# A change to a kernel

A Trainium2 kernel in Tile. Each change is traced through the code before it is run; then its result is given, and at the end why.

## The inputs

From the reference program:

~~~python
D_MODEL = 2048
BATCH = 1
SEQ = 512
DEPTH = 1
DEC_BATCH = 1
DEC_SEQ = 64
PAST_LEN = 128
CHUNK = 64
MIX_W = D_MODEL
ATT_W = MIX_W // 2
SSM_W = MIX_W // 4
POOL_W = MIX_W - ATT_W - SSM_W
N_HEADS = 16
HEAD_DIM = ATT_W // N_HEADS
N_PREV_CHUNKS = 8
PREV_ROWS = N_PREV_CHUNKS * CHUNK
BAND_ROWS = PREV_ROWS + CHUNK
REL_CLIP = 256
SSM_GC = 16
SSM_GROUPS = SSM_W // SSM_GC
SSM_STATE = 64
DT_MIN = 1e-3
DT_MAX = 1e-1
POOL_WINDOWS = (2, 4, 8, 16)
POOL_GROUP_W = POOL_W // len(POOL_WINDOWS)
POOL_HIST = max(POOL_WINDOWS) - 1
IN_COLS = 4 * ATT_W + 2 * SSM_W + 2 * POOL_W
IN_SPLITS = (ATT_W, 2 * ATT_W, 3 * ATT_W, 4 * ATT_W, 4 * ATT_W + SSM_W,
             4 * ATT_W + 2 * SSM_W, 4 * ATT_W + 2 * SSM_W + POOL_W)
EPS = 1e-6
NEG_INF = -1e30
kernel_name = 'hymba_streaming_encoder_step'
~~~

The reference program's inputs, by name, type and shape:

~~~text
x_prompt: float32 [1, 512, 2048]
x_sample: float32 [1, 64, 2048]
c_prompt: float32 [1, 2048]
c_sample: float32 [1, 2048]
cache_k: float32 [1, 1, 128, 16, 64]
cache_v: float32 [1, 1, 128, 16, 64]
state_ssm_re: float32 [1, 1, 32, 64]
state_ssm_im: float32 [1, 1, 32, 64]
state_pool: float32 [1, 1, 15, 512]
norm_g: float32 [1, 2048]
w_ada: float32 [1, 2048, 6144]
b_ada: float32 [1, 6144]
w_in: float32 [1, 2048, 6144]
rel_bias: float32 [1, 16, 513]
ssm_a_re: float32 [1, 32, 64]
ssm_a_im: float32 [1, 32, 64]
ssm_log_dt: float32 [1, 32]
ssm_b_re: float32 [1, 32, 64, 16]
ssm_b_im: float32 [1, 32, 64, 16]
ssm_c_re: float32 [1, 32, 16, 64]
ssm_c_im: float32 [1, 32, 16, 64]
ssm_d: float32 [1, 32, 16]
w_glu: float32 [1, 512, 1024]
b_glu: float32 [1, 1024]
w_pool: float32 [1, 4, 128, 128]
pool_scale: float32 [1, 512]
branch_norm_g: float32 [1, 2048]
w_out: float32 [1, 2048, 2048]
final_norm_g: float32 [2048]
~~~

## The kernel

This version passes the check below. Parts that the changes do not touch are left out, as marked.

~~~python
import math
from contextlib import ExitStack
import concourse.bass as bass
import concourse.tile as tile
from concourse import mybir
from concourse._compat import with_exitstack
from concourse.masks import make_identity
F32 = mybir.dt.float32
F32R = mybir.dt.float32r
I32 = mybir.dt.int32
AF = mybir.ActivationFunctionType
ALU = mybir.AluOpType
PSUM = bass.MemoryType.PSUM
D = 2048
NP = 512
NS = 64
# ... lines 17 to 22 stand in the diff
EXTW = 639
PW = 15 + NP + 15 + NS
WR = 3
# ... lines 26 to 32 stand in the diff
GT = (15, 11)
DISCN = 3
HELD = 3
LASTORD = (4, 0, 1, 2, 3)
LASTENG = ("PE", "DVE", "Activation")
WARM = 12
WLANE = 0
W1POS = 2
# ... lines 41 to 47 stand in the diff
    nc = tc.nc
    V, A, G, PE, SY = nc.vector, nc.scalar, nc.gpsimd, nc.tensor, nc.sync
    const = ctx.enter_context(tc.tile_pool(name="const", bufs=1))
    ckp = ctx.enter_context(tc.tile_pool(name="ckp", bufs=14))
    wp = ctx.enter_context(tc.tile_pool(name="wp", bufs=3))
    def ck(name, dt=F32, shape=(128, 4, NT)):
        return ckp.tile(list(shape), dt, tag="ck", name=name)
    def mul(o, a, b):
        V.tensor_tensor(o, a, b, op=ALU.mult)
    def add(o, a, b):
        V.tensor_tensor(o, a, b, op=ALU.add)
    def sub(o, a, b):
        V.tensor_tensor(o, a, b, op=ALU.subtract)
    def ts(o, a, s1_, s2_, op0, op1):
        V.tensor_scalar(o, a, s1_, s2_, op0=op0, op1=op1)
    def stt(o, a, s, b, op0, op1):
        V.scalar_tensor_tensor(o, in0=a, scalar=s, in1=b, op0=op0, op1=op1)
    ident = const.tile([128, 128], F32, name="ident")
    make_identity(nc, ident)
    onesr = const.tile([128, 128], F32R, name="onesr")
    V.tensor_scalar(onesr, ident, 0.0, 1.0, op0=ALU.mult, op1=ALU.add)
    ones = onesr.bitcast(F32)
    scT = const.tile([128, KT, 2], F32, name="scT")
    cTt = const.tile([128, KT, 2], F32, name="cTt")
    SY.dma_start(cTt, cT)
    A.activation(scT, cTt, AF.Silu)
    pre = const.tile([128, 1], F32, name="pre")
    A.activation(pre, ones[:, 0:1], AF.Sqrt)
    xc = [ck(f"xc{c}") for c in range(4)]
    for n in range(8):
        SY.dma_start(xc[n // 2][:, 2 * (n % 2):2 * (n % 2) + 2], xT[n])
    prm = const.tile([128, 4, KT], F32, name="prm")
    SY.dma_start(prm[:, 0], bsh)
    SY.dma_start(prm[:, 1], bsc)
    SY.dma_start(prm[:, 2], ng)
    SY.dma_start(prm[:, 3], gbr)
    ssqa = const.tile([128, NT], F32, name="ssqa")
    def rms_inv(pool, ssq, n, bias, hbias, shape, tag):
        v = pool.tile(shape, F32, tag=tag + "v", name="v")
        s = pool.tile(shape, F32, tag=tag + "s", name="s")
        ts(v, ssq, -0.5 / n, hbias, ALU.mult, ALU.add)
        if bias is None:
            A.activation(s, v, AF.Sqrt, scale=-2.0)
        else:
            A.activation(s, ssq, AF.Sqrt, scale=1.0 / n, bias=bias)
        r = pool.tile(shape, F32, tag=tag + "r", name="r")
        V.reciprocal(r, s)
        mul(s, r, r)
        mul(s, s, v)
# ... lines 97 to 116 stand in the diff
    def w_split():
        n = wstate[1]
# ... lines 119 to 127 stand in the diff
    def w_next(a):
        n = wstate[2]
        wstate[2] += 1
        while wstate[0] < min(n + 1 + WLOAD, len(wsrc)):
            w_load()
        while wstate[1] < min(n + 1 + WAHEAD, len(wsrc)):
            w_split()
        return [t.rearrange("p (a b) -> p a b", a=a) for t in wsplit.pop(n)]
    hh, hl = [], []
    st = ExitStack()
    sp = st.enter_context(tc.tile_pool(name="sp", bufs=4))
    s1 = st.enter_context(tc.tile_pool(name="s1", bufs=2))
    sc = s1.tile([128, KT, 32], F32, name="sc", bufs=1)
# ... lines 141 to 145 left out
    def load_w1(b):
        if b % 3 == 0:
            w3.append(ck("w3", F32, (128, 3, 768)))
        w = w3[-1][:, b % 3]
        SY.dma_start(w, wf1[b])
        w1t[b] = w
    def load_ada(b):
        for half in range(2):
            if b % 3 == 2:
                a = ck("adac", F32, (128, 8, 256))
# ... lines 156 to 168 left out
    V.tensor_reduce(out=eye4, in_=ident.rearrange("p (g t) -> p t g", g=4), op=ALU.add, axis=mybir.AxisListType.X)
    bg = const.tile([128, 8], F32, name="bg")
# ... lines 171 to 191 left out
        V.tensor_scalar(o, r, cf[0], None, op0=ALU.mult)
# ... lines 193 to 225 left out
        V.tensor_scalar(r0, r0, 0.5, None, op0=ALU.mult)
        mul(r2, r0, r0)
        cf = [(-1.0) ** i / math.factorial(2 * i + 1) for i in range(7, -1, -1)]
        V.tensor_scalar(sh, r2, cf[0], None, op0=ALU.mult)
# ... lines 230 to 236 left out
        V.tensor_scalar(ch_, r2, cf[0], None, op0=ALU.mult)
# ... lines 238 to 241 left out
        V.tensor_scalar(ch_, ch_, 1.0, None, op0=ALU.add)
# ... lines 243 to 283 left out
    first = ExitStack()
    first.enter_context(tc.manual_schedule(engines={getattr(mybir.EngineType, e) for e in ORDERED}))
    pas = {}
    def ada_mm(b, half):
        if half == 0:
            pas[b] = mtile("pa")
        pa = pas[b]
        for k in range(8 * half, 8 * half + 8):
            g = k % 4
            PE.matmul(pa[32 * g:32 * g + 32, 0:256], sc[:, k], adat[b, k // 8][:, k % 8], start=(k < 4),
                      stop=(k >= KT - 4))
    def ada_sel(b):
        pa = pas.pop(b)
        S = s1.tile([128, 256], F32, tag="S", name="S", bufs=1)
        A.copy(S, pa[:, 0:256])
        for z in range(2):
            PE.transpose(pa[:, 256 + 128 * z:384 + 128 * z], S[:, 128 * z:128 * z + 128], ident)
        m4 = s1.tile([128, 4], F32, tag="m4", name="m4", bufs=4)
        V.tensor_reduce(out=m4.rearrange("p (z t) -> p z t", z=2), op=ALU.add, axis=mybir.AxisListType.X,
                        in_=pa[:, 256:512].rearrange("p (z g t) -> p z t g", z=2, g=4)[:, :, 0:2])
# ... lines 304 to 308 left out
    acc = [wp.tile([128, NT], F32, tag="wh", name="acc") for _ in range(2)]
    for n in range(16):
        xv = xc[n // 4][:, n % 4]
        if n < 2:
            A.activation(acc[n], xv, AF.Square)
        else:
            sq = wp.tile([128, NT], F32, tag=("wl", "wr")[n % 2], name="sq")
            if n == 15 and 1:
                mul(sq, xv, xv)
            else:
                A.activation(sq, xv, AF.Square)
            if n < 16:
                add(acc[n % 2], acc[n % 2], sq)
# ... lines 322 to 330 stand in the diff
        for n, a in enumerate(acc):
            PE.matmul(pss[:, t:t + 1], a[:, t0:t0 + 128], ones[:, 0:1], start=n == 0, stop=n == len(acc) - 1)
    ada_mm(0, 0)
    ada_mm(0, 1)
    r = rms_inv(s1, pss[:, 0:5], D, None, -0.5 * EPS, [128, 5], "n")
    wsp = {}
    def split_w(b):
        w = w1t.pop(b)
        wh = wp.tile([128, 768], F32R, tag="wh", name="w1h")
        A.copy(wh, w)
        wl = wp.tile([128, 768], F32R, tag="wl", name="w1l")
# ... lines 342 to 365 stand in the diff
        c, i = divmod(b, 4)
        if i == 0:
            hh.append(ck(f"hh{c}", F32R))
            hl.append(ck(f"hl{c}", F32R))
        xv = xc[c][:, i]
        hs = s1.tile([128, 64], F32, tag="hs", name="hs", bufs=3)
        parts = [(0, slice(0, NP)), (1, slice(NP, NT))]
        for t, tk in parts[::-1] if b == 0 else parts:
            stt(xv[:, tk], xv[:, tk], m4[:, 2 + t:3 + t], rstdx[:, tk], ALU.mult, ALU.mult)
            if t:
                V.tensor_scalar(hs, xv[:, NP:NT], m4[:, 1:2], None, op0=ALU.add)
        for t, tk in parts:
            A.activation(hh[c][:, i, tk], xv[:, tk], AF.Identity, bias=m4[:, t:t + 1])
        for t, tk in ((0, slice(0, NP)), (1, slice(NP, NT))):
            stt(hl[c][:, i, tk], xv[:, tk], m4[:, t:t + 1], hh[c][:, i, tk].bitcast(F32), ALU.add, ALU.subtract)
        w, wh, wl = wsp.pop(b)
        blk[b] = w, wh, wl, hs
    def first_tiles(b, fs):
        w, wh, wl, hs = blk[b]
        c, i = divmod(b, 4)
        f0, l0 = b == 0, b == KT - 1
        for f in fs:
            if f < 6:
                wsl = slice(128 * f, 128 * f + 128)
                PE.matmul(f1p[f], wh[:, wsl], hh[c][:, i, 0:NP], start=f0, stop=False)
                PE.matmul(f1p[f], wl[:, wsl], hh[c][:, i, 0:NP], start=False, stop=False)
                PE.matmul(f1p[f], wh[:, wsl], hl[c][:, i, 0:NP], start=False, stop=l0)
# ... lines 393 to 398 left out
    for b in range(KT):
# ... lines 400 to 407 left out
        if b + 1 < KT:
# ... lines 409 to 411 left out
        if b + 1 < KT:
            ada_sel(b + 1)
            modulate(b + 1)
        if b == KT - 2:
# ... lines 416 to 420 left out
        for _ in range(DISCN if b >= 2 else 0):
# ... lines 422 to 424 left out
    for _ in dg_:
        pass
    SS = ck("SS", F32, (128, 384))
    A.copy(SS[:, 0:192], fS[:, 0:192])
    V.tensor_copy(SS[:, 192:384], fS[:, 192:384])
    fT = mtile("fT")
    i2 = ident.rearrange("p (a f t) -> p f a t", a=2, f=2)
    for f in range(6):
# ... lines 433 to 462 stand in the diff
            for _ in g:
                n += 1
                while done < len(units) and done * total < n * len(units):
                    units[done]()
                    done += 1
        while done < len(units):
            units[done]()
            done += 1
# ... lines 471 to 477 stand in the diff
        SY.dma_start(Tb, bass.AP(tensor=ext.tensor, offset=ext.offset + 2 * j * EXTW,
                                 ap=[[1, 128], [EXTW, 2], [1, 512]]))
        G.memset(Tb[0:64, :, 0:64], -1e30)
        Tbs[j] = Tb
    def kv_load(j):
        kv = ck("kv", F32, (128, 2304))
        kf, vf = kv[:, 0:704], kv[:, 704:704 + NT]
        vt = kv[:, 1280:2048].rearrange("p (b d) -> p b d", b=6)
        SY.dma_start(kf[:, NP:NP + 128], ckT[j])
# ... lines 487 to 513 stand in the diff
    def att_units(j):
        kf, vf, vt = kvs[j]
        Q1, Tb = Q1s[j], Tbs[j]
        K, PT, P = {}, [], {}
        def mid():
            K1 = ap1.tile([128, 2, 704], F32R, tag="K1", name="K1")
            K2 = ap1.tile([128, 2, 704], F32R, tag="K2", name="K2")
            K[0], K[1] = K1, K2
            for h in range(2):
                a, o = halves[h]
                A.copy(K1[a, h], kf[a])
                A.copy(K1[o, h], kf[a])
                sub(K2[a, h], kf[a], K1[a, h].bitcast(F32))
# ... lines 527 to 538 stand in the diff
            nk = 128 * (i + 1) if i < 4 else 192
            if i == 0:
                pt = ck("PT", F32, (128, 2304))
                PT.append((pt[:, 0:2048].rearrange("p (k q) -> p k q", k=4),
                           pt[:, 2048:2304].rearrange("p (k q) -> p k q", k=2)))
            p = ap1.tile([128, 512], F32, tag="P", name="P", bufs=4)
            P[h, i] = p
            s4 = ap1.tile([128, 4], F32, tag="s4", name="s4", bufs=4)
            if i < 4:
                q0 = q_col(h, 128 * i)
                qs, k0 = Q1[:, q0:q0 + 128], 0
                parts = [(slice(0, 128), h, 512 - nk)]
            else:
                qs, k0 = Q1[:, NP:NP + 128], NP
                parts = [(slice(0, 64), 0, 256), (slice(64, 128), 1, 320)]
                G.memset(p[:, 192:256], 0.0)
            ps = mtile("sps", (128, len(parts), nk))
            for n, (_, g, _) in enumerate(parts):
                for z in range(2):
                    PE.matmul(ps[:, n], qs, K[z][:, g, k0:k0 + nk], start=(z == 0), stop=(z == 1))
            for n, (r, g, b0) in enumerate(parts):
                V.tensor_tensor_reduce(out=p[r, 0:nk], in0=ps[r, n], in1=Tb[r, g, ::-1][:, b0:b0 + nk], scale=1.0,
# ... lines 561 to 565 left out
        def ptrans(h, i):
# ... lines 567 to 573 left out
            dst = ptp[:, 0:nb, q0:q0 + 128] if i < 4 else pts
# ... lines 575 to 578 left out
        def av():
# ... lines 580 to 585 left out
            for b in range(2):
                for h in range(2):
                    PE.matmul(avs[64 * h:64 * h + 64], vt[:, 4 + b, 64 * h:64 * h + 64],
                              PT[0][1][:, b, 64 * h:64 * h + 64], start=(b == 0), stop=(b == 1), skip_group_check=True)
            if j % 4 == 0:
                y_att.append(ck(f"yatt{j // 4}"))
            y = y_att[j // 4][:, j % 4]
            A.copy(y[:, 0:NP], av_)
            A.copy(y[:, NP:NT], avs)
            if j == 0:
                A.activation(ssqa, y, AF.Square)
            else:
                sq = ap1.tile([128, NT], F32, tag="sq", name="sq")
# ... lines 599 to 601 left out
        units = [mid, vtr]
        for n in range(len(hi) + 3):
# ... lines 604 to 607 left out
                    ptrans(*hi[n - 3])
            units.append(unit)
        units.insert(-1, lambda: None)
        units.append(av)
        return units
    order = ExitStack()
    if MANUAL:
        order.enter_context(tc.manual_schedule(engines={mybir.EngineType.PE}))
# ... lines 616 to 652 stand in the diff
    def branch_rstd(tiles, ssq, width, out):
        v, s = tiles
        for ch in range(2):
            ps = mtile("bps", (128, HC))
            cs = slice(HC * ch, HC * ch + HC)
            PE.matmul(ps, ones, ssq[:, cs], start=True, stop=True)
            ts(v[:, cs], ps, 1.0 / width, EPS, ALU.mult, ALU.add)
        A.activation(s, v, AF.Ln)
        A.activation(out, s, AF.Exp, scale=-0.5)
        mul(s, out, out)
        stt(s, s, -0.5, v, ALU.mult, ALU.mult)
        stt(out, s, 1.5, out, ALU.add, ALU.mult)
    Mo = s5.tile([128, 4, 4, 32], F32, name="Mo")
    G.memset(Mo, 0.0)
    NCH = NT // 4
    U4 = ck("U4", F32, (128, 4, 4, NCH))
    uv = uT.rearrange("p f (j s) -> p f s j", s=4)
    def u4(q):
        for s in range(4):
            (A.copy if s % 2 else V.tensor_copy)(U4[32 * s:32 * s + 32, q], uv[32 * q:32 * q + 32, :, s])
    gT = ck("gT")
    gview = gT.rearrange("p f (j t) -> p f t j", t=4)
    def s5_units(q):
        qs = slice(4 * q, 4 * q + 4)
        t_ = {}
        def op_x():
            ER = ck("ER", F32, (128, 2304))
# ... lines 680 to 688 left out
            bb = [bc[:, z].unsqueeze(2).to_broadcast([128, 4, 4, 32]) for z in range(2)]
# ... lines 690 to 701 left out
        def op_c():
            tA, tB, bc = t_["tA"], t_["tB"], t_["bc"]
            Ct = s5.tile([128, 2, 4, 5, 32], F32, tag="Ct", name="Ct")
            pb = [p_[:, qs].unsqueeze(3).to_broadcast([128, 4, 5, 32]) for p_ in (pwr, pwi)]
# ... lines 706 to 737 left out
        def op_g(fp):
# ... lines 739 to 747 left out
            a_, b_ = tA[:, fs, 0:NCH], tB[:, fs, 0:NCH]
# ... lines 749 to 762 left out
        def op_h():
# ... lines 764 to 767 left out
            for z in range(2):
                A.copy(hfin[:, z, qs], H[:, z, :, 128])
                A.copy(hfin[:, 2 + z, qs], H[:, z, :, NCH])
                A.copy(H[:, z, :, 128], h0[:, z, qs])
                V.memset(H[:, z, :, 0], 0.0)
            t_["H"] = H
        def op_y():
            Ct, H = t_["Ct"], t_["H"]
            for fp in range(2):
                yp = mtile("yp", (128, 2, NCH))
                for f2 in range(2):
                    f = 2 * fp + f2
                    PE.matmul(yp[:, f2], Mo[:, f].rearrange("p t c -> p (t c)"), U4[:, q, f], start=True, stop=False)
                    for z in range(2):
                        PE.matmul(yp[:, f2], Ct[:, z, f, 1:5].rearrange("p t c -> p (t c)"), H[:, z, f, 0:NCH],
                                  start=False, stop=(z == 1))
                for t in range(4):
                    A.activation(gview[32 * q:32 * q + 32, 2 * fp:2 * fp + 2, t], yp[32 * t:32 * t + 32],
                                 AF.Gelu_apprx_tanh)
            if q == 3:
# ... lines 788 to 799 stand in the diff
        branch_rstd([w[:, 0:NT] for w in ptemp()], ssqa, 1024, ssqa)
# ... lines 801 to 807 stand in the diff
    psc = zp.tile([128, 4], F32, name="psc")
# ... lines 809 to 816 stand in the diff
        G.memset(e[:, 0:15], 0.0)
# ... lines 818 to 826 stand in the diff
        src = e
        step = 1
        for i in range(g + 1):
            dst = w_[i % 2]
            lo = 2 * step - 1
            add(dst[:, lo:PW], src[:, lo:PW], src[:, lo - step:PW - step])
            src = dst
            step *= 2
        return lambda: pool_out(g, wn, e, src, w_[(g + 1) % 2], wpl)
    def pool_out(g, wn, e, src, df, wpl):
        y_pool = ypool[0]
        stt(df[:, 0:NP], src[:, 15:527], 1.0 / wn, e[:, 15:527], ALU.mult, ALU.subtract)
        stt(df[:, NP:NT], src[:, 542:606], 1.0 / wn, e[:, 542:606], ALU.mult, ALU.subtract)
        tw = zp.tile([128, 16], F32, tag="tw", name="tw")
        mul(tw[:, 0:wn - 1], src[:, 15:15 + wn - 1], cinv[:, 0:wn - 1])
        sub(df[:, 0:wn - 1], tw[:, 0:wn - 1], e[:, 15:15 + wn - 1])
        return lambda: lambda: pool_mm(g, df, wpl)
    def pool_mm(g, df, wpl):
        y_pool = ypool[0]
        for chn in range(2):
            po = mtile("po", (128, HC))
            cs = slice(HC * chn, HC * chn + HC)
            PE.matmul(po, wpl, df[:, cs], start=True, stop=True)
            A.activation(y_pool[:, g, cs], po, AF.Copy, scale=psc[:, g:g + 1])
        if g == 0:
            A.activation(ssqp, y_pool[:, g], AF.Square)
        else:
            sq = zp.tile([128, NT], F32, tag="e", name="sq3")
            A.activation(sq, y_pool[:, g], AF.Square)
            add(ssqp, ssqp, sq)
        return (lambda: pool_scale) if g == 3 else None
    def pool_scale():
        y_pool = ypool[0]
# ... lines 860 to 868 stand in the diff
        u = s5_units(q)
        units += u[0:2] + late + u[2:-1]
        late = u[-1:]
    units += [lambda: None] * 2 + late
    def split_g():
        a, b = ck("gh", F32R), ck("gl", F32R)
        gg.extend((a, b))
        for f in range(4):
            A.copy(a[:, f], gT[:, f])
            sub(b[:, f], gT[:, f], a[:, f].bitcast(F32))
    gg = []
    units.append(split_g)
    units[2:2] = [att_scale]
    interleave(gens, units, S5_SPREAD)
    gh, gl = gg
    y_ssm = ck("y_ssm")
    ssqs = s5.tile([128, NT], F32, tag="X", name="ssqs")
    for f in range(4):
        wh, wl = w_next(4)
# ... lines 888 to 895 stand in the diff
            for k in range(4):
                for ws, gs, first, last in ((wh, gh, True, False), (wh, gl, False, False), (wl, gh, False, True)):
                    for chn in range(2):
                        PE.matmul(ps[chn], ws[:, k, 128 * part:128 * part + 128],
                                  gs[:, k, HC * chn:HC * chn + HC], start=(k == 0 and first), stop=(k == 3 and last))
# ... lines 901 to 907 stand in the diff
            sq = s5.tile([128, NT], F32, tag="tB", name="sq2")
            A.activation(sq, y_ssm[:, f], AF.Square)
            add(ssqs, ssqs, sq)
    def ssm_scale():
        rstd = s5.tile([128, NT], F32, tag="XT", name="rstd")
        v = s5.tile([128, NT], F32, tag="tA", name="bv")
        s = s5.tile([128, NT], F32, tag="tB", name="bs")
        branch_rstd([v, s], ssqs, 512, rstd)
        for f in range(4):
            stt(y_ssm[:, f], y_ssm[:, f], prm[:, 3, 8 + f:9 + f], rstd, ALU.mult, ALU.mult)
    yh, yl = {}, {}
    def split_y(c, src):
        a, b = ck(f"yh{c}", F32R), ck(f"yl{c}", F32R)
        yh[c], yl[c] = a, b
# ... lines 922 to 936 stand in the diff
            k = 4 * c + i
            A.copy(ysp[k][:, 0:64], src[:, i, NP:NT])
            sub(ysp[k][:, 64:128], src[:, i, NP:NT], ysp[k][:, 0:64].bitcast(F32))
    for c, src in ((0, y_att[0]), (1, y_att[1]), (3, ypool[0]), (2, y_ssm)):
        split_y(c, src)
        split_sample(c, src)
    xo = []
    for t in range(5):
        n = 128 if t < 4 else 64
        x = ck(f"xo{t}", F32, (128, D))
        SY.dma_start(x[0:n], xp[t * 128:t * 128 + n] if t < 4 else xs)
        xo.append(x)
    ssqf = fin.tile([128, 5, 5], F32, name="ssqf", bufs=1)
    gates, accs, gfs, sums, tms = {}, {}, {}, {}, {}
    def gate_units(n):
        def acc_k(kp):
            if kp == 0:
                bgt = fin.tile([128, 512], F32, tag="gf", name="bgt", bufs=1)
                SY.dma_start(bgt, bass.AP(tensor=bgate.tensor, offset=bgate.offset + 512 * n, ap=[[0, 128], [1, 512]]))
                accs[n] = [fin.tile([128, 512], F32, tag=f"acc{t}", name="acc", bufs=1) for t in range(2)] + [bgt]
            a = fin.tile([128, 2, 512], F32, tag="ada2", name="ada2", bufs=ADA2)
            SY.dma_start(a, wada_g[n, :, 2 * kp:2 * kp + 2])
# ... lines 959 to 973 left out
        def bcast(t):
            if t == 0:
                gates[n] = []
            pg = pf.tile([128, 512], F32, tag="f", name="pg2")
# ... lines 978 to 1001 left out
    def out_group(po, held):
        for kk in range(8 - held):
            wh, wl = w_next(2)
# ... lines 1005 to 1032 left out
        V.tensor_reduce(out=s_[0:m, 0:1], in_=ssqf[0:m, t, 0:3], op=ALU.add, axis=mybir.AxisListType.X)
# ... lines 1034 to 1063 left out
    ws = [w_next(2) for _ in range(HELD)]
# ... lines 1065 to 1067 left out
    with tc.manual_schedule(engines={getattr(mybir.EngineType, e) for e in LASTENG}):
        r = {}
        t0 = None
        A.activation(pre, ssqf[:, 0, 0:1], AF.Sqrt)
        for t in LASTORD[:-1]:
# ... lines 1073 to 1085 left out
            t0 = t
        poB = pf.tile([128, 512], F32, tag="f", name="poB")
        for k, i, wh, wl in steps:
            out_steps((tl,), {tl: po[tl][:, hA]}, False, k == KO[15], wh[:, :, hA], wl[:, :, hA], k, i)
        for k, i, wh, wl in steps:
# ... lines 1091 to 1116 left out
def _layout(i):
    import numpy as np
    def f32(a):
        return np.ascontiguousarray(a)
    o = {}
    o["xp"] = f32(i["x_prompt"][0])
    o["xs"] = f32(i["x_sample"][0])
    o["xT"] = f32(np.concatenate([i["x_prompt"][0], i["x_sample"][0]], axis=0).reshape(576, 8, 2, 128).transpose(1, 3, 2, 0))
    c2 = np.concatenate([i["c_prompt"], i["c_sample"]], axis=0)
    o["cT"] = f32(c2.reshape(2, 16, 128).transpose(2, 1, 0))
    wa = i["w_ada"][0].reshape(16, 128, 3, 16, 128)
    o["wada_ss"] = f32(wa[:, :, 0:2].transpose(3, 1, 0, 2, 4).reshape(16, 128, 16, 256))
    o["wada_g"] = f32(i["w_ada"][0][:, 4096:].reshape(16, 128, 4, 512).transpose(2, 1, 0, 3))
    ba = i["b_ada"][0].reshape(3, 16, 128)
    o["bsh"] = f32(ba[0].T)
    o["bsc"] = f32(ba[1].T)
# ... lines 1133 to 1145 stand in the diff
    o["cv"] = f32(i["cache_v"][0, 0].reshape(128, 8, 128))
    def gs(a):
        r = a.reshape((4, 4, 2) + a.shape[1:])
        return np.moveaxis(r, [2, 3, 1, 0], [0, 1, 2, 3])
    o["sprm"] = f32(np.stack([gs(i["ssm_a_re"][0]).reshape(128, 16), gs(i["ssm_a_im"][0]).reshape(128, 16),
                              gs(np.repeat(i["ssm_log_dt"][0][:, None], 64, axis=1)).reshape(128, 16)], axis=1))
    o["sh0"] = f32(np.stack([gs(i["state_ssm_re"][0, 0]).reshape(128, 16),
                             gs(i["state_ssm_im"][0, 0]).reshape(128, 16)], axis=1))
    for n, k in (("sbr", "ssm_b_re"), ("sbi", "ssm_b_im"), ("scr", "ssm_c_re"), ("sci", "ssm_c_im")):
# ... lines 1155 to 1157 left out
        a = gs(a).reshape(2, 64, 16, 16)
        z = np.zeros((2, 64, 16, 2, 16), a.dtype)
        for g2 in range(2):
            z[g2, :, :, g2] = a[g2]
        o[n] = z.reshape(128, 16, 32)
    o["sd"] = f32(i["ssm_d"][0].reshape(4, 4, 32).transpose(0, 2, 1).reshape(128, 4))
    wg = i["w_glu"][0].reshape(4, 128, 2, 4, 128)
    o["wglu"] = f32(wg.transpose(3, 1, 0, 2, 4).reshape(4, 128, 4, 256))
    o["bglu"] = f32(i["b_glu"][0].reshape(8, 128).T)
    o["spool"] = f32(i["state_pool"][0, 0].reshape(15, 4, 128).transpose(2, 1, 0))
    o["wpool"] = f32(i["w_pool"][0])
    o["pscale"] = f32(i["pool_scale"][0].reshape(4, 128).T)
    o["gbr"] = f32(i["branch_norm_g"][0].reshape(16, 128).T)
    ko = list(range(8)) + list(range(12, 16)) + list(range(8, 12))
# ... lines 1172 to 1178 stand in the diff
         ("v_os", (64, 8, 128)), ("ssm_o", (128, 4, 16)), ("pool_o", (128, 2, 4, 15))]
def _build(nc, arrays):
    args = []
    for name in _INS:
        a = arrays[f"in_{name}_dram"]
        args.append(nc.dram_tensor(f"in_{name}_dram", a.shape, mybir.dt.from_np(a.dtype), kind="ExternalInput").ap())
    for n, (name, shape) in enumerate(_OUTS):
        args.append(nc.dram_tensor(f"out_{n}_dram", shape, F32, kind="ExternalOutput").ap())
    with tile.TileContext(nc) as tc:
        kernel_body(tc, *args)
def _unlayout(y_p, y_s, k_o, v_op, v_os, ssm_o, pool_o):
    import numpy as np
    k = k_o.reshape(16, 64, 576).transpose(2, 0, 1)
    s = ssm_o.reshape(2, 64, 4, 4, 4).transpose(2, 4, 3, 0, 1).reshape(4, 32, 64)
    p = pool_o.transpose(1, 3, 2, 0).reshape(2, 15, 512)
    c = np.ascontiguousarray
    return (c(y_p[None]), c(y_s[None]),
            c(k[None, None, 0:512]), c(v_op.reshape(1, 1, 512, 16, 64)), c(s[None, None, 0]), c(s[None, None, 1]),
            c(p[None, None, 0]),
            c(k[None, None, 512:576]), c(v_os.reshape(1, 1, 64, 16, 64)), c(s[None, None, 2]), c(s[None, None, 3]),
            c(p[None, None, 1]))
def kernel(**inputs):
    import concourse.bacc as bacc
    from concourse.bass_utils import run_bass_kernel_spmd
# ... lines 1203 to 1207 left out
~~~

## The check

Each version is built for the chip and then run in the instruction-level simulator with its race detector on. The run must end, and the outputs must be finite and agree with the reference within bounds. A version can fail by a data race, a semaphore race, a deadlock, NaN or inf, wrong values, a read of memory that it has not written, or a refusal by the build. The simulator fills memory that was never written with NaN and refuses most reads of bytes that still belong to an earlier tile. Tile gives a tile its slot at its first write; tiles of one tag take their slots in the order in which the code first writes them, while other ready work may be reordered; a deadlock over slots is found when the kernel is built.

## Change 1, to the kernel above

~~~diff
--- before.py
+++ after.py
@@ -17,6 +17,8 @@
 NT = NP + NS
 KT = D // 128
 HC = NT // 2
+NA = 448
+NB = NT - NA
 NH = 16
 EPS = 1e-6
 MAGIC = 12582912.0
@@ -26,7 +28,11 @@
 WLOAD = 2
 WAHEAD = 2
 ADA2 = 3
-S5_SPREAD = 231
+S5_SPREAD = 320
+ATT_SPREAD = 478
+GROUPS = ([[8 + j, j, 16 + j] for j in range(2, 8)] + [[32, 33], [34, 35]] +
+          [[24 + 2 * g, 25 + 2 * g, 40 + g] for g in range(4)] + [[44, 45], [46, 47]])
+GROUPS_Z = [[36, 37], [38, 39]]
 PRE = 2
 F1CUT = ((6,), (0,), (1, 2, 3, 4, 5))
 MANUAL = 0
@@ -41,7 +47,7 @@
 SPLIT0 = 1
 ORDERED = ("PE", "SP", "DVE", "Activation")
 @with_exitstack
-def kernel_body(ctx, tc, xp, xs, xT, cT, wada_ss, wada_g, bsh, bsc, bgate, ng, wf1, wrest,
+def kernel_body(ctx, tc, xp, xs, xT, cT, wada_ss, wada_g, bsh, bsc, bgate, ng, wf1, wg3, wg2,
                                    ext, ckT, cv, sprm, sbr, sbi, scr, sci, sh0, sd, wglu, bglu,
                                    spool, wpool, pscale, gbr, wout, gfin,
                                    y_p, y_s, k_o, v_op, v_os, ssm_o, pool_o):
@@ -97,20 +103,32 @@
         stt(r, s, 1.5, r, ALU.add, ALU.mult)
         return r
     psctx = ExitStack()
-    pp = psctx.enter_context(tc.tile_pool(name="pp", bufs=2, space=PSUM))
+    pp = psctx.enter_context(tc.tile_pool(name="pp", bufs=4, space=PSUM))
     pm = psctx.enter_context(tc.tile_pool(name="pm", bufs=4, space=PSUM))
     def mtile(name, shape=(128, 512)):
         return pm.tile(list(shape), F32, tag="m", name=name)
-    wsrc = [wrest[r, :, 8 * h:8 * h + 8] for r in range(38) for h in range(2)]
+    def pjtile(name, shape=(128, 512)):
+        return pp.tile(list(shape), F32, tag="pj", name=name)
+    def group_chunks(groups, g3, g2):
+        out = []
+        for g in groups:
+            if len(g) == 3:
+                out += [wg3[g3, :, 2 * n:2 * n + 2] for n in range(8)]
+                g3 += 1
+            else:
+                out += [wg2[g2, :, 4 * n:4 * n + 4] for n in range(4)]
+                g2 += 1
+        return out
+    wsrc = group_chunks(GROUPS, 0, 0)
     wsrc += [wglu[f] for f in range(4)]
-    wsrc += [wrest[r, :, 8 * h:8 * h + 8] for r in range(38, 42) for h in range(2)]
+    wsrc += group_chunks(GROUPS_Z, 10, 4)
     wsrc += [wout[n, kk] for n in range(4) for kk in range(8)]
     wraw, wsplit = {}, {}
     wstate = [0, 0, 0]
     def w_load():
         n = wstate[0]
-        t = wp.tile([128, 1024], F32, tag="wr", name="w", bufs=WR)
         src = wsrc[n]
+        t = wp.tile([128, 1024], F32, tag="wr", name="w", bufs=WR)[:, 0:src.shape[1] * src.shape[2]]
         SY.dma_start(t.rearrange("p (a b) -> p a b", a=src.shape[1]), src)
         wraw[n] = t
         wstate[0] += 1
@@ -119,9 +137,10 @@
         while wstate[0] <= n:
             w_load()
         t = wraw.pop(n)
-        wh = wp.tile([128, 1024], F32R, tag="wh", name="wh")
+        m = t.shape[1]
+        wh = wp.tile([128, 1024], F32R, tag="wh", name="wh")[:, 0:m]
         A.copy(wh, t)
-        wl = wp.tile([128, 1024], F32R, tag="wl", name="wl")
+        wl = wp.tile([128, 1024], F32R, tag="wl", name="wl")[:, 0:m]
         sub(wl, t, wh.bitcast(F32))
         wsplit[n] = (wh, wl)
         wstate[1] += 1
@@ -322,9 +341,9 @@
             else:
                 acc.append(sq)
     V.tensor_scalar(prm[:, 1], prm[:, 1], 1.0, None, op0=ALU.add)
-    warm = pp.tile([128, 2, 512], F32, tag="pj", name="warm")
+    warm = pjtile("warm")
     for n in range(WARM):
-        PE.matmul(warm[:, 0, 0:128], ident, xc[3][:, WLANE, 0:128], start=True, stop=True)
+        PE.matmul(warm[:, 0:128], ident, xc[3][:, WLANE, 0:128], start=True, stop=True)
     pss = mtile("pss", (128, 8))
     for t in range(5):
         t0 = 128 * t if t < 4 else NT - 128
@@ -342,24 +361,20 @@
         sub(wl, w, wh.bitcast(F32))
         wsp[b] = w, wh, wl
     dg = wp.tile([128, 5, 128], F32, tag="wh", name="dg")
-    rb = pp.tile([128, 2, 512], F32, tag="pj", name="rb")
+    rb = [pjtile("rb") for _ in range(2)]
     rstdx = s1.tile([128, NT], F32, tag="rstdx", name="rstdx", bufs=1)
     for t in range(5):
         V.tensor_scalar(dg[:, t], ident, r[:, t:t + 1], None, op0=ALU.mult)
         if t < 4:
-            PE.matmul(rb[:, 0, 128 * t:128 * t + 128], ones, dg[:, t], start=True, stop=True)
+            PE.matmul(rb[0][:, 128 * t:128 * t + 128], ones, dg[:, t], start=True, stop=True)
         else:
-            PE.matmul(rb[:, 1, 0:64], ones, dg[:, t, 64:128], start=True, stop=True)
+            PE.matmul(rb[1][:, 0:64], ones, dg[:, t, 64:128], start=True, stop=True)
     split_w(0)
     ada_sel(0)
-    A.copy(rstdx[:, NP:NT], rb[:, 1, 0:64])
-    A.copy(rstdx[:, 0:NP], rb[:, 0])
-    fA = pp.tile([128, 2, 512], F32, tag="pj", name="fA")
-    fB = pp.tile([128, 2, 512], F32, tag="pj", name="fB")
-    fC = mtile("fC")
-    fD = mtile("fD")
+    A.copy(rstdx[:, NP:NT], rb[1][:, 0:64])
+    A.copy(rstdx[:, 0:NP], rb[0])
+    f1p = [pjtile("f1") for _ in range(4)] + [mtile("f1m") for _ in range(2)]
     fS = mtile("fS", (128, 384))
-    f1p = [fA[:, 0], fA[:, 1], fB[:, 0], fB[:, 1], fC, fD]
     blk = {}
     def modulate(b):
         m4 = m4s.pop(b)
@@ -433,30 +448,60 @@
         PE.matmul(fT[:, 64 * f:64 * f + 64], SS[:, 128 * (f % 3):128 * (f % 3) + 128], i2[:, f // 3], start=True,
                   stop=True)
     st.close()
-    def f1_pieces(f):
-        return [(f1p[f], 0, NP), (fT[:, 64 * f:64 * f + 64], NP, NS)]
+    def f1_piece(f, z):
+        return [(fT[:, 64 * f:64 * f + 64], NP, NS)] if z else [(f1p[f], 0, NP)]
     pend = []
-    def proj_steps(done):
-        ps = pp.tile([128, 2, 512], F32, tag="pj", name="pj")
-        for k in range(KT):
-            if k % 8 == 0:
-                wh, wl = w_next(8)
-            c, i = divmod(k, 4)
-            for ws, hs, first, last in ((wh, hh, True, False), (wh, hl, False, False), (wl, hh, False, True)):
-                for ch in range(2):
-                    PE.matmul(ps[:, ch, 0:HC], ws[:, k % 8], hs[c][:, i, HC * ch:HC * ch + HC],
-                              start=(k == 0 and first), stop=(k == KT - 1 and last))
-            if k == KT - 1:
-                nxt = done(ps)
-                if callable(nxt):
-                    pend.append(nxt)
-            yield
-            if k in (2, 7, 12) and pend:
-                nxt = pend.pop(0)()
-                if callable(nxt):
-                    pend.append(nxt)
-    def pj_pieces(ps):
-        return [(ps[:, 0, 0:HC], 0, HC), (ps[:, 1, 0:NP - HC], HC, NP - HC), (ps[:, 1, NP - HC:HC], NP, NS)]
+    def run_pend():
+        if pend:
+            nxt = pend.pop(0)()
+            if callable(nxt):
+                pend.append(nxt)
+    def proj_group(done, done_b, bs):
+        nf = len(done)
+        kc = 2 if nf == 3 else 4
+        n = 0
+        for ch in range(KT // kc):
+            last = ch == KT // kc - 1
+            wh, wl = w_next(kc)
+            if ch == 0:
+                pa = [pjtile("pj") for _ in range(nf)]
+                pb = pjtile("pjb")
+            parts = list(range(nf)) + [nf]
+            if last:
+                parts = parts[-1:] + parts[:-1]
+            for f in parts:
+                for kk in range(kc):
+                    k = kc * ch + kk
+                    c, i = divmod(k, 4)
+                    f0, l0 = k == 0, k == KT - 1
+                    if f < nf:
+                        wsl = slice(128 * f, 128 * f + 128)
+                        PE.matmul(pa[f][:, 0:NA], wh[:, kk, wsl], hh[c][:, i, 0:NA], start=f0, stop=False)
+                        PE.matmul(pa[f][:, 0:NA], wh[:, kk, wsl], hl[c][:, i, 0:NA], start=False, stop=False)
+                        PE.matmul(pa[f][:, 0:NA], wl[:, kk, wsl], hh[c][:, i, 0:NA], start=False, stop=l0)
+                    else:
+                        o = pb[:, 0:128 * nf]
+                        PE.matmul(o, hh[c][:, i, NA:NT], wh[:, kk], start=f0, stop=False)
+                        PE.matmul(o, hh[c][:, i, NA:NT], wl[:, kk], start=False, stop=False)
+                        PE.matmul(o, hl[c][:, i, NA:NT], wh[:, kk], start=False, stop=l0)
+                    if l0 and f == nf:
+                        b_ = bs()
+                        nt = b_.shape[1] // 128
+                        with tc.high_priority():
+                            A.copy(b_, pb[:, 0:128 * nt])
+                    if l0 and f < nf:
+                        nxt = done[f](pa[f][:, 0:NA])
+                        if callable(nxt):
+                            pend.append(nxt)
+                    if l0 and f == nf - 2:
+                        bt = mtile("bt", (128, nt, 128))
+                        for g in range(nt):
+                            PE.transpose(bt[:, g], b_[:, 128 * g:128 * g + 128], ident)
+                        done_b(bt, pb)
+                    yield
+                    n += 1
+                    if n % 7 == 3:
+                        run_pend()
     def interleave(gens, units, total):
         n, done = 0, 0
         for g in gens:
@@ -471,7 +516,7 @@
     at = ExitStack()
     ap1 = at.enter_context(tc.tile_pool(name="ap1", bufs=1, reuse_waits="tile"))
     y_att = []
-    kvs, Q1s, Tbs = {}, {}, {}
+    kvs, kvt, Q1s, Tbs = {}, {}, {}, {}
     halves = [(slice(0, 64), slice(64, 128)), (slice(64, 128), slice(0, 64))]
     def att_load(j):
         Tb = ap1.tile([128, 2, 512], F32, tag="Tb", name="Tb", bufs=2)
@@ -487,27 +532,38 @@
         SY.dma_start(vt[:, 4], cv[:, j])
         G.memset(vt[64:128, 5], 0.0)
         kvs[j] = (kf, vf, vt)
+        kvt[j] = kv
     def q_col(h, t0):
         return t0 if h == 0 else t0 + 640 if t0 < NP else t0 + 64
     def evac_q(j, pieces):
-        Q1 = ap1.tile([128, 2 * NT], F32R, tag="Q1", name="Q1", bufs=2)
-        Q1s[j] = Q1
+        if j not in Q1s:
+            Q1s[j] = ap1.tile([128, 2 * NT], F32R, tag="Q1", name="Q1", bufs=2)
+        Q1 = Q1s[j]
         for ps, t0, n in pieces:
             for h in range(2):
                 a, o = halves[h]
                 c0 = q_col(h, t0)
-                A.activation(Q1[a, c0:c0 + n], ps[a], AF.Copy, scale=0.125)
-                stt(Q1[o, c0:c0 + n], ps[a], 0.125, Q1[a, c0:c0 + n].bitcast(F32), ALU.mult, ALU.subtract)
+                if h == 0 or t0 + n <= NP or t0 >= NP:
+                    dst = Q1[:, c0:c0 + n]
+                else:
+                    dst = Q1[:, 576:1152].rearrange("p (a b) -> p a b", b=64)[:, 0:9:8]
+                    ps = ps.rearrange("p (a b) -> p a b", a=2)[:, ::-1]
+                A.activation(dst[a], ps[a], AF.Copy, scale=0.125)
+                stt(dst[o], ps[a], 0.125, dst[a].bitcast(F32), ALU.mult, ALU.subtract)
     def evac_k(j, pieces):
         kf = kvs[j][0]
         for ps, t0, n in pieces:
-            o = t0 if t0 < NP else 640
-            A.copy(kf[:, o:o + n], ps)
+            if t0 < NP < t0 + n:
+                A.copy(kvt[j][:, t0:t0 + 384].rearrange("p (a b) -> p a b", a=2)[:, :, 0:64],
+                       ps.rearrange("p (a b) -> p a b", a=2))
+            else:
+                o = t0 if t0 < NP else 640
+                A.copy(kf[:, o:o + n], ps)
+    def store_k(j):
+        kf = kvs[j][0]
         SY.dma_start(k_o[j, :, 0:NP], kf[:, 0:NP])
         SY.dma_start(k_o[j, :, NP:NT], kf[:, 640:704])
     def evac_v(j, pieces):
-        if j not in kvs:
-            kv_load(j)
         vf = kvs[j][1]
         for ps, t0, n in pieces:
             V.tensor_copy(vf[:, t0:t0 + n], ps)
@@ -527,12 +583,19 @@
                 sub(K2[o, h], kf[a], K1[a, h].bitcast(F32))
         def vtr():
             pv = mtile("pv", (128, 4, 128))
-            for i in range(4):
-                PE.transpose(pv[:, i], vf[:, 128 * i:128 * i + 128], ident)
-            pw = mtile("pw", (128, 128))
-            PE.transpose(pw[0:64], vf[:, NP:NT], ident)
-            A.copy(vt[:, 0:4], pv)
-            A.copy(vt[0:64, 5], pw[0:64])
+            if j < 2:
+                for i in range(4):
+                    PE.transpose(pv[:, i], vf[:, 128 * i:128 * i + 128], ident)
+                pw = mtile("pw", (128, 128))
+                PE.transpose(pw[0:64], vf[:, NP:NT], ident)
+                A.copy(vt[:, 0:4], pv)
+                A.copy(vt[0:64, 5], pw[0:64])
+            else:
+                for i in range(4):
+                    n = min(128, NA - 128 * i)
+                    PE.transpose(pv[0:n, i], vf[:, 128 * i:128 * i + n], ident)
+                A.copy(vt[:, 0:3], pv[:, 0:3])
+                A.copy(vt[0:64, 3], pv[0:64, 3])
             SY.dma_start(v_op[:, j].rearrange("(b p) d -> p b d", p=128), vt[:, 0:4])
             SY.dma_start(v_os[:, j], vt[0:64, 5])
         def softmax(h, i):
@@ -616,37 +679,49 @@
     for j in range(2):
         att_load(j)
         kv_load(j)
-    kv_load(2)
     first.close()
-    evac_v(0, f1_pieces(2))
-    evac_k(0, f1_pieces(1))
-    evac_q(0, f1_pieces(0))
-    evac_q(1, f1_pieces(3))
-    evac_k(1, f1_pieces(4))
-    evac_v(2, f1_pieces(5))
-    def proj_v(j):
-        yield from proj_steps(lambda ps: evac_v(j, pj_pieces(ps)))
-    def proj_kq(j):
-        att_load(j)
-        for e in (evac_k, evac_q):
-            yield from proj_steps(lambda ps, e=e: e(j, pj_pieces(ps)))
-    def proj_u(f):
-        yield from proj_steps(lambda ps: evac_u(f, ps))
+    for z in range(2):
+        evac_k(0, f1_piece(0, z))
+        evac_v(0, f1_piece(1, z))
+        evac_q(0, f1_piece(2, z))
+        evac_k(1, f1_piece(3, z))
+        evac_v(1, f1_piece(5, z))
+        evac_q(1, f1_piece(4, z))
+    store_k(0)
+    store_k(1)
+    def group_kqv(j):
+        def b(bt, pb):
+            vt = kvs[j][2]
+            V.tensor_copy(vt[64:128, 3], pb[0:64, 256:384])
+            V.tensor_copy(vt[0:64, 5], pb[64:128, 256:384])
+            evac_k(j, [(bt[:, 0], NA, NB)])
+            store_k(j)
+            evac_q(j, [(bt[:, 1], NA, NB)])
+        return proj_group([lambda ps, e=e: e(j, [(ps, 0, NA)]) for e in (evac_k, evac_q, evac_v)], b,
+                          lambda: (kv_load(j), kvt[j][:, 2048:2304])[1])
     uTs = []
-    def evac_u(f, ps):
-        if f == 0:
-            uTs.append(ck("uT"))
-        A.copy(uTs[0][:, f].rearrange("p (c t) -> p c t", c=2), ps[:, :, 0:HC])
-    interleave([proj_v(1), proj_kq(2), proj_v(3)], att_units(0) + att_units(1), 64)
-    for j in range(2, 7):
-        units = att_units(j)
-        interleave([proj_kq(j + 1), proj_v(j + 2) if j < 6 else proj_u(0)], units, 48)
-    interleave([proj_u(f) for f in range(1, 4)], att_units(7), 48)
+    def group_u(f0):
+        def a(f, ps):
+            if f == 0:
+                uTs.append(ck("uT"))
+            A.copy(uTs[0][:, f, 0:NA], ps)
+        return proj_group([lambda ps, f=f0 + i: a(f, ps) for i in range(2)],
+                          lambda bt, pb: A.copy(uTs[0][:, f0:f0 + 2, NA:NT], bt), lambda: kvt[7][:, 2048:2304])
+    aus = {}
+    def att_unit(j, n):
+        if n == 0:
+            if 1 <= j < NH // 2 - 1:
+                att_load(j + 1)
+            aus[j] = att_units(j)
+            assert len(aus[j]) == 16
+        aus[j][n]()
+    interleave([group_kqv(j) for j in range(2, 8)] + [group_u(0), group_u(2)],
+               [lambda j=j, n=n: att_unit(j, n) for j in range(8) for n in range(16)], ATT_SPREAD)
     uT = uTs[0]
     at.close()
     zs = ExitStack()
     yp_ = ctx.enter_context(tc.tile_pool(name="ysp", bufs=1))
-    ysp0 = yp_.tile([128, 8, 128], F32R, name="ysp0")
+    ysp0 = yp_.tile([128, 4, 128], F32R, name="ysp0")
     zp = zs.enter_context(tc.tile_pool(name="zp", bufs=1, reuse_waits="tile"))
     ss = ExitStack()
     s5 = ss.enter_context(tc.tile_pool(name="s5", bufs=1, reuse_waits="tile"))
@@ -788,12 +863,15 @@
                 SY.dma_start(ssm_o, hfin)
         return [op_x, op_c, op_xt, lambda: op_e(0), lambda: op_e(1), lambda: op_e(2), op_k, lambda: op_g(0),
                 lambda: op_g(1), op_s, op_h, op_y]
-    def gate_z(y, ps):
-        z = zp.tile([128, 2, HC], F32, tag="z", name="z")
+    def z_a(y, ps):
+        z = zp.tile([128, NA], F32, tag="z", name="z")
         with tc.high_priority():
-            A.activation(z, ps[:, :, 0:HC], AF.Silu)
-        yv = y.rearrange("p (c t) -> p c t", c=2)
-        mul(yv, yv, z)
+            A.activation(z, ps, AF.Silu)
+        mul(y[:, 0:NA], y[:, 0:NA], z)
+    def z_b(y, bt, bS):
+        z = bS[:, 0:2 * NB].rearrange("p (f t) -> p f t", f=2)
+        A.activation(z, bt[:, 0:2], AF.Silu)
+        mul(y[:, :, NA:NT], y[:, :, NA:NT], z)
     def ptemp():
         return [zp.tile([128, PW], F32, tag=f"w{z}", name=f"w{z}") for z in range(2)]
     def att_scale():
@@ -801,7 +879,7 @@
     def gate_att(f, ps):
         y = y_att[f // 4][:, f % 4]
         stt(y, y, prm[:, 3, f:f + 1], ssqa, ALU.mult, ALU.mult)
-        gate_z(y, ps)
+        z_a(y, ps)
     cinv = zp.tile([128, 16], F32, name="cinv")
     for t in range(16):
         G.memset(cinv[:, t:t + 1], 1.0 / (t + 1))
@@ -809,8 +887,8 @@
     SY.dma_start(psc, pscale)
     ssqp = zp.tile([128, NT], F32, name="ssqp")
     ypool = []
-    def pool_branch(g, ps):
-        wn = 2 << g
+    es = {}
+    def pool_b(g, bt):
         if g == 0:
             ypool.append(ck("y_pool"))
         e = zp.tile([128, PW], F32, tag="e", name="e")
@@ -818,9 +896,13 @@
         SY.dma_start(e[:, 527:542], spool[:, g])
         wpl = zp.tile([128, 128], F32, tag="wpl", name="wpl")
         SY.dma_start(wpl, wpool[g])
-        for pv_, t0, n in pj_pieces(ps):
-            o = 15 + t0 if t0 < NP else 542
-            A.copy(e[:, o:o + n], pv_)
+        A.copy(e[:, 15 + NA:15 + NP], bt[:, 0:NP - NA])
+        A.copy(e[:, 542:606], bt[:, NP - NA:NB])
+        es[g] = e, wpl
+    def pool_a(g, ps):
+        wn = 2 << g
+        e, wpl = es.pop(g)
+        A.copy(e[:, 15:15 + NA], ps)
         SY.dma_start(pool_o[:, 0, g], e[:, 512:527])
         SY.dma_start(pool_o[:, 1, g], e[:, 591:606])
         w_ = ptemp()
@@ -860,9 +942,26 @@
         branch_rstd([w[:, 0:NT] for w in ptemp()], ssqp, 512, ssqp)
         for f in range(4):
             stt(y_pool[:, f], y_pool[:, f], prm[:, 3, 12 + f:13 + f], ssqp, ALU.mult, ALU.mult)
-    gens = [proj_steps(lambda ps, f=f: gate_att(f, ps)) for f in range(8)]
-    gens += [proj_steps(lambda ps, g=g: pool_branch(g, ps)) for g in range(4)]
-    gens += [proj_steps(lambda ps, f=f: gate_z(ypool[0][:, f], ps)) for f in range(4)]
+    def group_b(bb):
+        t = []
+        def bs(n):
+            t.append(zp.tile([128, 384], F32, tag="bS", name="bS")[:, 0:n])
+            return t[0]
+        return bs, lambda bt, pb: bb(bt, t[0])
+    def group_zp(g):
+        y = y_att[g // 2][:, 2 * (g % 2):2 * (g % 2) + 2]
+        def b(bt, bS):
+            z_b(y, bt, bS)
+            pool_b(g, bt[:, 2])
+        bs, db = group_b(b)
+        return proj_group([lambda ps: gate_att(2 * g, ps), lambda ps: gate_att(2 * g + 1, ps),
+                           lambda ps: pool_a(g, ps)], db, lambda: bs(384))
+    def group_z(y, f0):
+        def a(f, ps):
+            z_a(y()[:, f], ps)
+        bs, db = group_b(lambda bt, bS: z_b(y()[:, f0:f0 + 2], bt, bS))
+        return proj_group([lambda ps, f=f0 + i: a(f, ps) for i in range(2)], db, lambda: bs(256))
+    gens = [group_zp(g) for g in range(4)] + [group_z(lambda: ypool[0], f) for f in (0, 2)]
     units = [lambda: (u4(0), u4(1)), lambda: (u4(2), u4(3))]
     late = []
     for q in range(4):
@@ -888,8 +987,7 @@
         ps2 = {}
         for part in (1, 0):
             if part == 0:
-                pg_ = pp.tile([128, 2, 512], F32, tag="pj", name="pg")
-                ps = [pg_[:, chn, 0:HC] for chn in range(2)]
+                ps = [pjtile("pg", (128, HC)) for chn in range(2)]
             else:
                 ps = [mtile("pgb", (128, HC)) for chn in range(2)]
             ps2[part] = ps
@@ -901,7 +999,8 @@
         sg = s5.tile([128, 2, HC], F32, tag="tA", name="sg")
         for chn in range(2):
             A.activation(sg[:, chn], ps2[1][chn], AF.Sigmoid, bias=bg[:, 4 + f:5 + f])
-        stt(y_ssm[:, f].rearrange("p (c t) -> p c t", c=2), pg_[:, :, 0:HC], bg[:, f:f + 1], sg, ALU.add, ALU.mult)
+        for chn in range(2):
+            stt(y_ssm[:, f, HC * chn:HC * chn + HC], ps2[0][chn], bg[:, f:f + 1], sg[:, chn], ALU.add, ALU.mult)
         if f == 0:
             A.activation(ssqs, y_ssm[:, f], AF.Square)
         else:
@@ -922,15 +1021,15 @@
         for i in range(4):
             A.copy(a[:, i], src[:, i])
             sub(b[:, i], src[:, i], a[:, i].bitcast(F32))
-    interleave([proj_steps(lambda ps, f=f: gate_z(y_ssm[:, f], ps)) for f in range(4)], [ssm_scale], 4)
+    interleave([group_z(lambda: y_ssm, f) for f in (0, 2)], [ssm_scale], 4)
     ss.close()
     zs.close()
     psctx.close()
     order.close()
     pf = ctx.enter_context(tc.tile_pool(name="pf", bufs=8, space=PSUM, reuse_waits="tile"))
     fin = ctx.enter_context(tc.tile_pool(name="fin", bufs=2, reuse_waits="tile"))
-    ysp1 = fin.tile([128, 8, 128], F32R, name="ysp1", bufs=1)
-    ysp = [(ysp0, ysp1)[k // 8][:, k % 8] for k in range(KT)]
+    ysp1 = fin.tile([128, 12, 128], F32R, name="ysp1", bufs=1)
+    ysp = [ysp0[:, k] if k < 4 else ysp1[:, k - 4] for k in range(KT)]
     KO = list(range(8)) + list(range(12, 16)) + list(range(8, 12))
     def split_sample(c, src):
         for i in range(4):
@@ -1133,13 +1232,11 @@
     o["bgate"] = f32(i["b_ada"][0][4096:].reshape(1, 2048))
     o["ng"] = f32(i["norm_g"][0].reshape(16, 128).T)
     wi = i["w_in"][0].reshape(16, 128, 48, 128)
-    order = [0, 8, 16, 1, 9, 18]
-    rest = [17]
-    for j in range(2, 8):
-        rest += [8 + j, j] + [17 + j] * (j < 7)
-    rest += list(range(32, 36)) + list(range(24, 32)) + list(range(40, 44)) + list(range(44, 48)) + list(range(36, 40))
+    order = [8, 16, 0, 9, 1, 17]
     o["wf1"] = f32(wi[:, :, order].reshape(16, 128, 768))
-    o["wrest"] = f32(wi[:, :, rest].transpose(2, 1, 0, 3))
+    for n in (3, 2):
+        cols = [g for g in GROUPS + GROUPS_Z if len(g) == n]
+        o[f"wg{n}"] = f32(wi[:, :, cols].transpose(2, 1, 0, 3, 4).reshape(len(cols), 128, 16, 128 * n))
     rb = i["rel_bias"][0]
     o["ext"] = f32(np.concatenate([rb[:, 129:513], np.repeat(rb[:, 512:513], 255, axis=1)], axis=1))
     o["ckT"] = f32(i["cache_k"][0, 0].reshape(128, 8, 128).transpose(1, 2, 0))
@@ -1172,7 +1269,7 @@
     o["wout"] = f32(i["w_out"][0].reshape(16, 128, 4, 512)[ko].reshape(8, 2, 128, 4, 512).transpose(3, 0, 2, 1, 4))
     o["gfin"] = f32(i["final_norm_g"].reshape(1, 2048))
     return o
-_INS = ["xp", "xs", "xT", "cT", "wada_ss", "wada_g", "bsh", "bsc", "bgate", "ng", "wf1", "wrest", "ext", "ckT", "cv",
+_INS = ["xp", "xs", "xT", "cT", "wada_ss", "wada_g", "bsh", "bsc", "bgate", "ng", "wf1", "wg3", "wg2", "ext", "ckT", "cv",
         "sprm", "sbr", "sbi", "scr", "sci", "sh0", "sd", "wglu", "bglu", "spool", "wpool", "pscale", "gbr",
         "wout", "gfin"]
 _OUTS = [("y_p", (512, 2048)), ("y_s", (64, 2048)), ("k_o", (8, 128, 576)), ("v_op", (512, 8, 128)),
~~~

### Trace

1. Hunks in order.
 - NA=448, NB=128; spreads 320 and 478; GROUPS and GROUPS_Z.
 - Signature: `wrest` becomes `wg3, wg2`.
 - PSUM: `pp` goes from 2 two-bank tiles to 4 one-bank tiles, tag "pj"; `pm` stays at 4.
 - `wsrc` chunks; weight tiles sliced to 768 or 1024 columns.
 - `warm`, `rb`, `f1p` on one-bank tiles.
 - `proj_group` replaces `proj_steps`; tokens 448..575 go through `pb`, a staging copy and `bt` (tag "m").
 - `evac_q`, `evac_k`, `store_k`, `vtr`; `group_kqv`, `group_u`, `att_unit`.
 - `ysp0`/`ysp1` resized; `z_a`, `z_b`, `pool_b`, `pool_a`, tag "bS"; GLU on `pjtile`; host layout.

2. Do weights match consumers? Columns by the reference: q 0-7, k 8-15, v 16-23, z_att 24-31, u 32-35, z_ssm 36-39, pool 40-43, z_pool 44-47. `[8 + j, j, 16 + j]` is k,q,v, and the callbacks are `(evac_k, evac_q, evac_v)`. `[24+2g, 25+2g, 40+g]` meets gate_att, gate_att, pool_a. GROUPS holds 10 triples and 4 pairs; `group_chunks(GROUPS_Z, 10, 4)` reads wg2[4..5], and the host list has six pairs, z_ssm last. GLU chunks lie between, as the code consumes them. wg3 is (10,128,16,384), so a chunk is 2×384=768; wg2 gives 4×256=1024. `w_next(kc)` divides both properly. `order = [8,16,0,9,1,17]` is k0,v0,q0,k1,q1,v1; the evacuations take 0,1,2,3,5(v),4(q). Matches. `_INS` and the signature agree.

3. PSUM total: 4 + 4 banks = 8. First phase: warm, rb0, rb1 take three "pj" slots; the four f1 tiles need one free slot plus the three releases. warm has only its matmuls, and rb is copied out by `A.copy(rstdx...)` before `first_tiles`. After `pss`, which is read before fS is written, the "m" tiles are two f1m, fS and one for pa or fT, the same count as fC, fD, fS. In a triple group pa×3 + pb = 4 slots, filled only after the previous group's evacuations, all emitted earlier. No circular wait.

4. `proj_group` last chunk: parts become [nf,0,..]. For nf=3 there are 8×4×2 = 64 steps; zero-based, pb ends at 57, f0 at 59, f1 at 61, f2 at 63. `b_` and `nt` are set at 57, before `f == nf - 2` uses them at 61. pb has `hh[c][:, i, NA:NT]` stationary (128×128) and `wh[:, kk]` moving (384): output [token, column], one accumulation group alone in its bank. The transposes return [column, token].

5. Does `evac_q` land right? Piece (0,448): h0 to 0:448, h1 to 640:1088. Piece (448,128): h0 to 448:576, which is prompt then sample, right. h1: Q1[576:1152] in 9 blocks of 64, blocks 0 and 8, i.e. 576:640 and 1088:1152; `ps` reversed gives sample, prompt. q_col gives 576 for sample and 640+448=1088 for prompt. The rebinding of `ps` happens at h=1, the last trip, so h=0 is untouched. A reversed view already feeds VectorE through `Tb[r, g, ::-1]`.

6. `evac_k`: kvt[448:832] as 2×192, first 64 of each: 448:512 and 640:704. The cache at 512:640 and vf from 704 stay untouched. Initial z=0: 0<512<512 is false, giving 0:512; z=1 gives 640:704. `store_k` follows both halves.

7. v for j≥2: vt[64:128,3] receives pb[0:64] (tokens 448..511), vt[0:64,5] the samples; `vtr` fills vt[:,0:3] and vt[0:64,3] from vf 0:448, all written by `evac_v`. Every row of `vt[:, 0:4]` thus has a writer before its store. Staging 2048:2304 lies beyond vt, which ends at 2048.

8. Could an attention unit run before its data? Unit index u goes out at step 3.734u. Unit 0 of j starts near 59.75j; group j ends at 64(j−1). For j=2: 119.5 against 64; j=5: 299 against 256; j=7: 418 against 384. Tb(j+1) is loaded at unit (j,0), before unit (j+1,0). The 16-unit assertion: two, plus len(hi)+3, plus two; with nine (h,i) pairs (i=4 serves both heads) it is 16. The definition of `hi` is left out.

9. Q1 has two slots: evac_q(2) is emitted at n=61, when indices below 16.3 are out, so all of j=0 is; evac_q(7) at n=381 finds indices below 102, and j=5 ends at 95. Is the "ck" ring of 14 exceeded? hh and hl take 8. At kv_load(7), n=377: kv6, kv7, two y_att, two PT at most for j=6: 14, with j=5 ended. At uT, n≈427: j=6 is over, leaving kv7, uT, two y_att, two PT: 14. It fits exactly, with no tile waiting on a later reader.

10. Space: zp loses 512 B in z and gains 1536 B in bS; ysp0 shrinks 2048 B; net −1024 B there. Later ysp1 grows by the 2048 B that ysp0 gave up. No growth.

11. Pool order: `pool_b` at f=1 sets `es[g]`, `pool_a` at f=2 pops it. e is covered: memset 0:15, 15:463 by pool_a, 463:527 and 542:606 by pool_b, DMA at 527:542. Must the square in `pool_mm` precede gating of y_pool? The chain from g=3 needs five `run_pend` calls through `pool_scale`; in the next 48-step group they occur at n=3,10,17,24,31. The first z_a comes at 43, after all five. For g<3 the e, w and wpl tiles are freed by n=17, well before pool_b at 61.

12. z_b overwrites bS, which the transposes read; bt depends on those transposes, so the reuse is ordered. y_pool now appears at step 61, sooner against the S5 units. hh/hl 8, y_att 2, U4, gT, y_pool make 13, leaving one for ER, uT being freed by the first two units. The old schedule also had y_pool alive beside the later q's; some lines of S5 are left out.

13. GLU: two pg tiles per f, each read by its own `stt` with sg in SBUF, so only one PSUM tensor input, as the Trainium skill's PSUM page requires of VectorE. wh ring of 3: splits reach n+2, whose slot frees with chunk n−1, already emitted. ssm_scale runs at n=1 of its interleave, before z_a.

14. The forecast is a pass. The riskiest new access is the strided head-1 write of Q1, closed by `[:, 0:9:8]` together with `[:, ::-1]`; the remaining doubt is the exact 14-slot fit and unseen S5 lines.

Verdict before the run: it passes the check (chance of passing: 82 in 100).

### Result

The version passed the check. It also gave the right result on a Trainium2 chip.

## Why change 1 passed

A near version deadlocked:

~~~text
DeadlockException: Deadlock detected!
Tile PT_3811 (needed by I-3917, InstTensorCopy from kernel.py::641) is waiting for a slot of tag 'ck' of pool 'ckp' (bufs=14); all of that tag's slots are held by PT_3655, hh0_268, hh1_527, hh2_825, hh3_1135, hl0_269, hl1_528, hl2_826, hl3_1136, kv_2860, kv_3315, kv_3774, yatt0_1870, yatt1_3582.
Tile av_3999 (needed by I-4000, InstMatmult from kernel.py::648) is waiting for a slot of tag 'm' of pool 'pm' (bufs=4); all of that tag's slots are held by tp_3915, tp_3927, tp_3943, tp_3978.
[cut]
~~~

From that version to this one:

~~~diff
--- before.py
+++ after.py
@@ -457,5 +457,5 @@
             if callable(nxt):
                 pend.append(nxt)
-    def proj_group(done, done_b, bs, head=None):
+    def proj_group(done, done_b, bs):
         nf = len(done)
         kc = 2 if nf == 3 else 4
@@ -467,6 +467,4 @@
                 pa = [pjtile("pj") for _ in range(nf)]
                 pb = pjtile("pjb")
-                if head:
-                    head()
             parts = list(range(nf)) + [nf]
             if last:
@@ -701,5 +699,5 @@
             evac_q(j, [(bt[:, 1], NA, NB)])
         return proj_group([lambda ps, e=e: e(j, [(ps, 0, NA)]) for e in (evac_k, evac_q, evac_v)], b,
-                          lambda: kvt[j][:, 2048:2304], lambda: kv_load(j))
+                          lambda: (kv_load(j), kvt[j][:, 2048:2304])[1])
     uTs = []
     def group_u(f0):
~~~

The tightest place is the `ck` ring: `ckp` has `bufs=14`. The `hh` and `hl` tiles hold 8 slots and the two `yatt` tiles hold 2, which leaves 4 for `kv` and `PT`. One pair j being worked on needs its `kv` and two `PT` tiles, so only one further `kv` fits.

What keeps it right is `lambda: (kv_load(j), kvt[j][:, 2048:2304])[1]`. It allocates `kv` only at the staging copy in the last chunk. For j=7 that is n=5·64+57=377. By `done * total < n * len(units)` with 478 and 128, the last unit of j=5 (index 95) goes out at n=355, so its `kv` and `PT` tiles already have their last readers.

The near version called `kv_load(j)` through `head()` at chunk 0, n=320. There only indices up to 85 are out, so j=5 is at its sixth unit. The message lists eight `hh`/`hl`, `yatt0`, `yatt1`, `kv_2860`, `kv_3315`, `kv_3774` and `PT_3655`, which is 14. `PT_3811` waits; likely the three `kv` are j=5, 6 and 7, and the two `PT` belong to j=5. The oldest `kv` cannot be released before `av` reads both `PT`. The deciding rule, `bufs` slots per tag, comes from the code and the message.

The trace in hindsight. Step 9 decided it: at `kv_load(7)`, n=377, 8 + kv6, kv7 + two `yatt` + two `PT` = 14, "with j=5 ended", which is the very count that the near version broke. Step 14 ranked the strided Q1 write as the riskiest access and left the 14-slot fit as a doubt; the near run shows that the fit was the narrow place. The pass settles that fit and the S5 `ck` tiles of step 12 for the build, and the chip's right result settles the values. Step 8 (`hi`) and step 12 rested on left-out lines.

To carry over. When a change moves the first write of a tile in a shared tag, as `kv_load` here, count the live tiles of that tag at the step where the slot is now taken and at each later first write of the tag, and check that they stay within `bufs`.
